# A change to a kernel

A Trainium2 kernel in raw Bass. Each change is traced through the code before it is run; then its result is given, and at the end why.

## The inputs

From the reference program:

~~~python
D_MODEL = 1024
BATCH = 1
SEQ = 512
DEPTH = 1
MEM_LEN = 256
HEAD_DIM = 64
ATTN_WIDTH = D_MODEL // 2
N_Q_HEADS = ATTN_WIDTH // HEAD_DIM
N_KV_HEADS = N_Q_HEADS // 4
Q_PER_KV = N_Q_HEADS // N_KV_HEADS
WINDOW = 128
BLOCK = 128
CONV_CH = D_MODEL // 4
CONV_WIDTH = 31
MEM_WIDTH = D_MODEL // 4
N_MEM_HEADS = MEM_WIDTH // HEAD_DIM
MIX_WIDTH = ATTN_WIDTH + CONV_CH + MEM_WIDTH
ROPE_THETA = 500000.0
ROPE_DIM = HEAD_DIM // 4
D_FF = 256 * math.ceil(8 * D_MODEL / 3 / 256)
EPS = 1e-6
Q_COLS = N_Q_HEADS * HEAD_DIM
KV_COLS = N_KV_HEADS * HEAD_DIM
GLU_COLS = 2 * CONV_CH
MQ_COLS = N_MEM_HEADS * HEAD_DIM
IN_COLS = Q_COLS + 2 * KV_COLS + GLU_COLS + MQ_COLS
SPLITS = [Q_COLS, Q_COLS + KV_COLS, Q_COLS + 2 * KV_COLS, Q_COLS + 2 * KV_COLS + GLU_COLS]
DEPTH_2 = 2
N_MIXERS = 2
N_HEADS = 16
N_KV_HEADS_2 = 4
GROUP = N_HEADS // N_KV_HEADS_2
IDX_HEADS = 8
IDX_DIM = 64
TOPK_MAX = 256
Q_BLOCK = 128
ROPE_THETA_2 = 10000.0
CONV_WIDTH_2 = 3
NORM_EPS = 1e-6
def setup_inputs(seed=0):
    out = dict(first_inputs(seed))
    for name, value in second_inputs(seed + 1).items():
        if name != "x":
            out[name + "_2"] = value
    return out
def setup_inputs(seed=0):
    import zlib
    import numpy as np
    out = dict(_drawn_inputs(seed))
    spreads = {}
    factors = {'g_q': 7.972,
     'g_k': 7.877,
     'sinks': 64.0,
     'b_dw': 3.859,
     'g_conv_ln': 2.918,
     'b_conv_ln': 8.0,
     'g_mem': 8.0,
     'g_mq': 8.0,
     'g_mk': 8.0,
     'norm1_g_2': 4.602,
     'norm2_g_2': 7.299,
     'attn_q_norm_g_2': 8.0,
     'attn_k_norm_g_2': 8.0,
     'idx_k_ln_g_2': 8.0,
     'idx_k_ln_b_2': 8.0}
    for name, (base, spread) in spreads.items():
        noise = np.random.default_rng([zlib.crc32(name.encode()), seed]).standard_normal(out[name].shape)
        drawn = base * np.exp(spread * noise) if base else spread * noise
        out[name] = __import__('jax').numpy.asarray(drawn.astype(out[name].dtype))
    for name, factor in factors.items():
        out[name] = (out[name] * factor).astype(out[name].dtype)
    return out
~~~

## The kernel

This version passes the check below. Parts that the changes do not touch are left out, as marked.

~~~python
import math
from contextlib import ExitStack
import concourse.bass as bass
from concourse import mybir
P = 128
T = 512
NT = T // P
D = 1024
KD = D // P
F = 2816
NF = F // P
EPS = 1e-6
# ... lines 13 to 21 left out
END = 229344
HD = 64
NEG = -1e30
TAPS = 31
# ... lines 26 to 38 left out
class Token:
    def __init__(self, sem, value, t):
        self.sem, self.value, self.t = sem, value, t
class Event:
    def __init__(self):
        self.tokens = None
        self.parked = []
# ... lines 46 to 67 left out
class Tasks:
    def __init__(self):
        self.queue, self.n, self.now, self.live = [], 0, 0.0, 0
    def go(self, chain, *args):
        self.live += 1
        self._push(self.now, chain(*args))
# ... lines 74 to 76 left out
    def set(self, event, *tokens):
        event.tokens = list(tokens)
        for gen, need in event.parked:
            self._push(self.now, gen, need)
    def run(self):
# ... lines 82 to 100 left out
        assert not self.live, f"{self.live} chains wait for ever"
class Queue:
    def __init__(self, key, sem, fixed, per, later=0.06):
        self.key, self.sem, self.fixed, self.per, self.later = key, sem, fixed, per, later
        self.count, self.t = 0, 0.0
        self.seen = {}
        self.items = []
    def _waits(self, after):
        out = {}
        start = self.t
        for x in tokens_of(after):
            start = max(start, x.t)
            if x.value > self.seen.get(x.sem, 0):
                self.seen[x.sem] = out[x.sem] = x.value
        return list(out.items()), start
    def add(self, after, fn, n=0, signal=True):
        waits, start = self._waits(after)
        self.t = start + self.fixed + self.per * n
        self.items.append((waits, fn, self.sem if signal else None, 1))
        if not signal:
            return None
        self.count += 1
        return Token(self.sem, self.count, self.t + self.later)
    def dma(self, after, sem, counts, out, in_, n):
        waits, start = self._waits(after)
        self.t = max(self.t, start - 1.4) + n / 3.3e5
        counts[sem] = counts.get(sem, 0) + 16
        self.items.append((waits, lambda e: e.dma_start(out, in_), sem, 16))
        return Token(sem, counts[sem], max(self.t, start) + 2.0)
    def wait(self, after):
        waits, _ = self._waits(after)
        self.items.append((waits, None, None, 0))
    def play(self, e):
        for waits, fn, sem, inc in self.items:
# ... lines 135 to 137 left out
                continue
            ins = fn(e)
            if sem is not None:
                ins.then_inc(sem, inc)
# ... lines 142 to 148 stand in the diff
        self.asked.append(e)
        self._serve()
        yield e
        return e.item, e.tokens
    def give(self, item, *tokens):
        self.free.append((item, list(tokens)))
        self._serve()
    def _serve(self):
        while self.asked and self.free:
            e = self.asked.pop(0)
            e.item, tokens = self.free.pop(0)
            self.tasks.set(e, *tokens)
class Bank:
    def __init__(self, n, i, ap, free):
        self.n, self.i, self.ap, self.free = n, i, ap, free
class Acc:
    def __init__(self, bank, total, width):
        self.bank, self.total, self.width = bank, total, width
# ... lines 167 to 169 left out
        self.tasks, self.ps = tasks, ps
# ... lines 171 to 174 left out
    def take(self, n=1):
        e = Event()
        self.asked.append((e, n))
        self._serve()
        yield e
        return e.item
# ... lines 181 to 196 left out
    def give(self, b, *tokens):
        for j in range(b.i, b.i + b.n):
            self.held[j] = False
            self.done[j] = list(tokens)
        self._serve()
class Unit:
    def __init__(self, key, src, width, lo):
        self.key, self.src, self.width, self.lo = key, src, width, lo
class Stream:
    def __init__(self, k, units):
        self.k, self.units = k, units
# ... lines 208 to 221 left out
    def split(self):
        k = self.k
        for i, u in enumerate(self.units):
            if u.lo == "ada":
                continue
            w, free = yield from self.slots.take()
            yield self.landed[i]
            yield k.act
            raw = k.raw[:, i % NRAW, :u.width]
            hi, lo = k.whi[:, w, :u.width], k.wlo[:, w, :u.width]
            t_hi = k.act.add([self.landed[i], free], lambda e, hi=hi, raw=raw: e.activation(hi, raw, ACT.Copy), u.width)
            k.tasks.go(self.split_lo, i, u, w, raw, hi, lo, t_hi, free)
# ... lines 234 to 252 left out
class Kernel:
    def __init__(self, nc, ctx, io):
        self.nc, self.io = nc, io
        sem = self.sem = lambda name: ctx.enter_context(nc.semaphore(name))
        self.tasks = Tasks()
        self.pe = Queue("pe", sem("s_pe"), 0, 1 / 2400, 0.2)
        self.act = Queue("act", sem("s_act"), 0.17, 0.00083)
        self.dve = Queue("dve", sem("s_dve"), 0.16, 0.00104)
        self.pool = Queue("pool", sem("s_pool"), 0.2, 0.0021)
        self.sp = Queue("sp", None, 0, 0)
        self.counts = {}
        self.s_raw = [sem(f"s_raw{i}") for i in range(NRAW)]
        self.s_x = [sem(f"s_x{i}") for i in range(NT)]
# ... lines 266 to 271 stand in the diff
            size = 4
            for n in shape[1:]:
                size *= n
            o = off[0] if at is None else at
            if at is None:
                off[0] += (size + 31) // 32 * 32
            return nc.alloc_sbuf_tensor_at(name, shape, dt, offset=o)
        self.sb = sb
        self.x = sb("x", [P, NT, D])
        self.xh = sb("xh", [P, KD, T], F32R)
        self.xl = sb("xl", [P, KD, T], F32R)
        self.raw = sb("raw", [P, NRAW, D])
        self.whi = sb("whi", [P, NW, D], F32R)
        self.wlo = sb("wlo", [P, NW, D], F32R)
        self.ident = sb("ident", [P, P])
        self.small = sb("small", [P, NSMALL])
        self.pos = sb("pos", [P, 2 * NT], I32)
        self.cs1 = sb("cs1", [P, 2, NT, 8])
# ... lines 290 to 302 stand in the diff
        self.xn = Slots(self.tasks, xn)
        self.row_tok, self.row_free = {}, {r: [] for r in "ABG"}
# ... lines 305 to 310 stand in the diff
        self.t_mhalf = self.pool.add([], lambda e: e.memset(self.mhalf[:, :], -0.5))
    def sm(self, name, i=None):
        a, b = SMALL[name]
        return self.small[:, a:b] if i is None else self.small[:, a + i:a + i + 1]
# ... lines 315 to 318 left out
    def add(self, after, out, a, b):
        fn = [lambda e: e.tensor_tensor(out, a, b, ALU.add)]
        n = out.free_size()
        return self.soonest(after, (self.dve, fn, n), (self.pool, fn, n))
# ... lines 323 to 331 left out
    def region_alloc(self, at):
        state = [at]
        def o(name, shape, dt=F32):
            size = 4
            for n in shape[1:]:
                size *= n
            t = self.sb(name, shape, dt, at=state[0])
            state[0] += (size + 31) // 32 * 32
            assert state[0] <= END, (name, state[0])
            return t
        o.state = state
        return o
    def mark(self):
        return [Token(q.sem, q.count, q.t) for q in (self.pe, self.act, self.dve, self.pool) if q.count]
    def load_row(self, r, src, after=()):
        e = self.row_tok[r] = Event()
        need = [self.row_free[r], list(after)]
        self.row_free[r] = []
        def load():
            yield need
            t = self.sp.dma(need, self.s_row[r], self.counts, self.row[r][:, :], src.partition_broadcast(P), 4 * P * D)
            self.tasks.set(e, t)
        self.tasks.go(load)
    def load_mod(self, r, l, cc, after=()):
        self.load_row(r, self.mods[6 * l + cc], [self.mod_tok[l, cc], list(after)])
    def mm(self, out, pairs, first, last, after, signal=False):
        tok = None
        n = out.shape[-1]
        n = n if n >= 256 else 4 * n
        for i, (a, b, toks) in enumerate(pairs):
            end = i == len(pairs) - 1
            st, sp = first and i == 0, last and end
# ... lines 364 to 369 left out
    def transposes(self, bank, tiles, after):
        t = None
        for i, a in enumerate(tiles):
            t = self.pe.add([bank.free, after, self.t_ident], lambda e, i=i, a=a: e.transpose(
                bank.ap[:, i * P:i * P + P], a, self.ident[:, :]), P, signal=i == len(tiles) - 1)
        return t
    def split(self, hi, lo, src, after):
        n = hi.free_size()
        t_hi = self.act.add(after, lambda e: e.activation(hi, src, ACT.Copy), n)
        yield t_hi
        t_lo = self.dve.add([after, t_hi], lambda e: e.tensor_tensor(lo, src, hi.bitcast(F32), ALU.subtract), n)
        return [t_hi, t_lo]
    def rstd(self, ms, after):
        n = ms.shape[1]
        t = self.pool.add(after, lambda e: e.tensor_scalar(ms, ms, EPS, None, ALU.add))
        return self.pool.add([t, self.t_mhalf], lambda e: e.tensor_tensor(
            ms, ms, self.mhalf[:, 0:n], ALU.pow), 70 * n + 80)
    def norm(self, tt, shift):
        x = self.x[:, tt, :]
        buf, free = yield from self.xn.take()
        xn = buf[:, :]
        ms, rs = self.stat[:, 0, tt:tt + 1], self.stat[:, 1, tt:tt + 1]
# ... lines 392 to 399 left out
        t = self.dve.add([t_sq, t_rs, self.row_tok["A"]], lambda e: e.scalar_tensor_tensor(
            xn, x, rs, self.row["A"][:, :], ALU.mult, ALU.mult), D)
# ... lines 402 to 407 left out
        cols = slice(tt * P, tt * P + P)
        toks = []
        for half in range(2):
# ... lines 411 to 413 left out
            t_t = self.transposes(bank, [xn[:, k * P:k * P + P] for k in ks], [t])
            yield t_t
            k4 = slice(4 * half, 4 * half + 4)
            src = bank.ap.rearrange("p (k t) -> p k t", k=4)
# ... lines 418 to 441 left out
    def tail(self, tt, c0, bank, tok, scale, shift, before=()):
# ... lines 443 to 456 left out
        banks = {}
# ... lines 458 to 490 left out
    def tok_proj(self, groups, lhs, unit, scale, shift, started=None):
        banks = []
        for _ in range(NT):
# ... lines 494 to 496 left out
        for gi, ks in enumerate(groups):
            end = gi == len(groups) - 1
            for kk, tt in [(kk, tt) for tt in range(NT) for kk in ks] if end else [(kk, tt) for kk in ks for tt in range(NT)]:
                cols = slice(tt * P, tt * P + P)
                ready = self.w.ready[unit(kk)]
                ah, al, split = lhs(kk)
# ... lines 503 to 555 left out
    def down(self, name, groups, h, scale, shift):
        split = {f: Event() for ks in groups for f in ks}
# ... lines 558 to 565 left out
        def split_h(g, free):
            for f in groups[g]:
# ... lines 568 to 570 left out
                toks = yield from self.split(hi, lo, self.ht[:, f, :], [h[f], free])
                self.tasks.set(split[f], toks)
        def started(g, tok):
            self.tasks.set(done[g], tok)
        def run(end):
            for g in range(1, len(groups)):
                self.tasks.go(split_h, g, [end] if g < 3 else [done[g - 2]])
# ... lines 578 to 584 stand in the diff
        for n in (2, 4, 4, 4, 4, 4):
            groups.append(list(range(f0, f0 + n)))
            f0 += n
        split, split_h, run = self.down(name, groups, h, scale, shift)
        self.tasks.go(split_h, 0, m0)
        own = Event()
        def borrow():
            bufs = []
            for _ in range(3):
                bufs.append((yield from self.xn.take()))
            self.tasks.set(own, [b[1] for b in bufs])
            yield [split[f] for f in range(16, NF)]
            for b in bufs:
                self.xn.give(b[0], [split[f] for f in range(16, NF)])
# ... lines 599 to 605 stand in the diff
            self.tasks.set(done, t)
        def times_up(p, j, bank, ends, silu, done):
            f = 2 * p + j
            hf, ps = self.ht[:, f, :], bank.ap[:, T * j:T * j + T]
# ... lines 610 to 613 left out
        def give(bank, events):
            yield events
            self.banks.give(bank, events)
        for p in range(NF // 2):
# ... lines 618 to 620 left out
                for j in range(2):
                    self.tasks.go((gated, times_up)[g], p, j, bank, ends, silu[j], events[j])
                self.tasks.go(give, bank, events)
            if p == 1:
# ... lines 625 to 630 stand in the diff
        o = self.region_alloc(self.at_angles)
        n = NT * 40
        f = [o(f"ang{i}", [P, n]) for i in range(4)]
        iv = [o(f"angi{i}", [P, n], I32) for i in range(2)]
# ... lines 635 to 640 left out
        for i, (c0, m, name) in enumerate(((0, 8, "inv1"), (8, 32, "inv2"))):
            pb = posf[:, NT * i:NT * i + NT].unsqueeze(2).to_broadcast([P, NT, m])
            ib = self.sm(name).unsqueeze(1).to_broadcast([P, NT, m])
# ... lines 644 to 670 left out
        for i, shift in ((0, 0.25), (1, 0.0)):
# ... lines 672 to 686 left out
        self.t_angles = Event()
# ... lines 688 to 707 left out
        _, l, cc, kd = key
# ... lines 709 to 745 left out
    def head_norm(self, src, n, y, ms, tok, free, between=None):
        s3 = src.rearrange("p (h d) -> p h d", d=HD)
        y3 = y.rearrange("p (h d) -> p h d", d=HD)
        t = self.act.add([tok, free], lambda e: e.activation(y, src, ACT.Square, scale=HD ** -0.5), n * HD)
        extra = []
        if between:
            extra = yield from between()
        yield t
        t = self.dve.add([t], lambda e: e.tensor_reduce(ms, y3, AX_X, ALU.add), n * HD)
        yield t
        t = self.rstd(ms, [t])
        yield t
        t = self.dve.add([t, extra], lambda e: e.tensor_tensor(
            y3, s3, ms.unsqueeze(2).to_broadcast([P, n, HD]), ALU.mult), n * HD)
        return t
    def twice(self, buf, after):
        return self.dve.add(after, lambda e: e.tensor_copy(buf[:, :, 1, :], buf[:, :, 0, :]), buf.shape[1] * HD // 2)
    def stacked(self, buf, heads, t, dst, free, lo=None):
        bank = yield from self.banks.take()
        n = len(heads)
        yield t
        t_t = self.transposes(bank, [buf[:, h].rearrange("p a d -> p (a d)") for h in heads], [t])
        yield t_t, free
        src = bank.ap[:, :n * P].rearrange("p (h t) -> p h t", t=P)
        t_hi = self.act.add([t_t, free], lambda e: e.activation(dst, src, ACT.Copy), n * P)
        yield t_hi
        if lo is None:
            t_lo = self.dve.add([t_t, t_hi], lambda e: e.tensor_tensor(
                dst[HD:P], src[HD:P], dst[HD:P].bitcast(F32), ALU.subtract), n * P)
        else:
            t_lo = self.dve.add([t_t, t_hi, free], lambda e: e.tensor_tensor(
                lo, src, dst.bitcast(F32), ALU.subtract), n * P)
        self.banks.give(bank, t_hi, t_lo)
        return [t_hi, t_lo], t_t
    def token_proj(self, tt, keys, rows, width, last, xh=None, xl=None, need=None):
        xh = self.xh if xh is None else xh
        xl = self.xl if xl is None else xl
        need = self.xt[tt] if need is None else need
        bank = yield from self.banks.take()
        cols = slice(tt * P, tt * P + P)
        tok = None
        for i, key in enumerate(keys):
            ready = self.w.ready[key]
            yield [ready, need]
            _, wh, wl = ready.item
            for r in range(rows):
                kd = rows * i + r
                if kd >= KD:
                    break
                c = slice(width * r, width * r + width)
                end = r == rows - 1 or kd == KD - 1
                tok = self.mm(
                    bank.ap[:, :width],
                    [(xh[:, kd, cols], wh[:, c], [ready]),
                     (xh[:, kd, cols], wl[:, c], []),
                     (xl[:, kd, cols], wh[:, c], [])],
                    kd == 0, kd == KD - 1, [bank.free, need], signal=end,
                )
            if last:
                self.w.release(key, tok)
            yield self.pe
        return bank, tok
    def attend(self, tiles, t_p, pts, acc, parts, need, read):
        (ph, pl), fp = yield from pts.take()
        bank = yield from self.banks.take()
# ... lines 811 to 820 left out
        pts.give((ph, pl), tok)
        if acc.n == acc.total:
            self.tasks.set(acc.done, tok)
    def attended(self, acc_ev, outs, total, width, hi, lo, free, ys):
        o, _ = yield from outs.take()
        bank = yield from self.banks.take()
        acc = acc_ev.item = Acc(bank, total, width)
        self.tasks.set(acc_ev)
        yield acc.done, free
        src = bank.ap[:, :width].rearrange("p (k t) -> p k t", k=hi.shape[1])
        s = yield from self.split(hi, lo, src, [acc.done, free])
        self.banks.give(bank, s)
# ... lines 833 to 838 stand in the diff
        yield t0
        for name, g, scale in (("q", "gq", HD ** -0.5), ("k", "gk", 1.0)):
            C, S = v["C" + name], v["S" + name]
            t = add(t0, lambda e, g=g, scale=scale: e.tensor_scalar(self.sm(g), self.sm(g), scale, None, ALU.mult), 100)
            gb = self.sm(g).unsqueeze(1)
            add([t], lambda e, C=C, gb=gb: e.tensor_copy(C[:, :, 16:64], gb[:, :, 16:64].to_broadcast([P, NT, 48])), 192)
            for h in range(2):
                a, b = slice(8 * h, 8 * h + 8), slice(8 - 8 * h, 16 - 8 * h)
                add([t], lambda e, C=C, gb=gb, a=a: e.tensor_tensor(
                    C[:, :, a], self.cs1[:, 0], gb[:, :, a].to_broadcast([P, NT, 8]), ALU.mult), 32)
                t1 = add([t], lambda e, S=S, gb=gb, a=a, b=b: e.tensor_tensor(
                    S[:, :, a], self.cs1[:, 1], gb[:, :, b].to_broadcast([P, NT, 8]), ALU.mult), 32)
                if h == 0:
                    add([t1], lambda e, S=S, a=a: e.tensor_scalar(S[:, :, a], S[:, :, a], -1.0, None, ALU.mult), 32)
        t = add(t0, lambda e: e.tensor_scalar(self.sm("gmq"), self.sm("gmq"), HD ** -0.5, None, ALU.mult), 100)
        t = add([t], lambda e: e.tensor_scalar(v["nsink"][:, :], self.sm("sinks"), -1.0, None, ALU.mult), 8)
        self.tasks.set(v["tab"], t)
    def rope16(self, v, tt, y, buf, n, name, after):
        C, S = v["C" + name], v["S" + name]
        out, tmp = buf[:, :, 0, :], buf[:, :, 1, :]
        y3 = y.rearrange("p (h d) -> p h d", d=HD)
        add = self.pool.add
        t = [add(after, lambda e: e.tensor_tensor(
            out, y3, C[:, tt, :].unsqueeze(1).to_broadcast([P, n, HD]), ALU.mult), n * HD)]
        for h in range(2):
            a, b = slice(8 * h, 8 * h + 8), slice(8 - 8 * h, 16 - 8 * h)
            t.append(add(after, lambda e, a=a, b=b: e.tensor_tensor(
                tmp[:, :, a], y3[:, :, b], S[:, tt, a].unsqueeze(1).to_broadcast([P, n, 8]), ALU.mult), n * 8))
        return add(t, lambda e: e.tensor_tensor(out[:, :, 0:16], out[:, :, 0:16], tmp[:, :, 0:16], ALU.add), n * 16)
    def mix(self):
        io, banks, tasks = self.io, self.banks, self.tasks
        pool, act, dve = self.pool, self.act, self.dve
        m0 = [self.mark(), [self.mod_tok[0, cc] for cc in range(6)]]
        yield m0
        o = self.region_alloc(self.region + 8192)
        hp = o("hp", [P, 2, 30 + T])
        cacc = o("cacc", [P, 2, T])
        at_y = o.state[0]
        Y = Slots(tasks, [o(f"mixy{i}", [P, T]) for i in range(2)], m0)
        QR = Slots(tasks, [o(f"mixqr{i}", [P, 8, 2, HD]) for i in range(2)], m0)
        qs1 = o("mixqs1", [P, 8, P], F32R)
# ... lines 880 to 904 stand in the diff
        t = pool.add([m0], lambda e: e.memset(mask[:, :, :], 0.0), 256)
        t = pool.add([t], lambda e: e.affine_select(
            mask[:, 0, :], mask[:, 0, :], [[-1, 256]], ALU.is_ge, NEG, base=0, channel_multiplier=1), 256)
        t = pool.add([t], lambda e: e.affine_select(
# ... lines 909 to 912 left out
        m1, over = Event(), Event()
        def borrow():
            bufs = []
# ... lines 916 to 924 stand in the diff
        tasks.go(borrow)
        y_tok = {(kk, tt): Event() for kk in range(KD) for tt in range(NT)}
        q_end = [Event() for _ in range(NT)]
        t_h = [Event(), Event()]
        first = {}
        def glu(j, ab, at, gb, gt):
# ... lines 931 to 935 left out
            t = dve.add([t, at[j], m0], lambda e: e.tensor_tensor(hp[:, j, 30:30 + T], aa, sig, ALU.mult), T)
# ... lines 937 to 947 left out
        def conv():
            t_c = [None, None]
            yield t_h
            for i in range(TAPS):
                for j in range(2):
                    yield dve
                    src, wc, acc = hp[:, j, i:i + T], self.sm("wdw", TAPS * j + i), cacc[:, j, :]
# ... lines 955 to 964 left out
            def normed(tt):
# ... lines 966 to 968 left out
                src = bank.ap[:, 0:256]
# ... lines 970 to 982 left out
            for j in range(2):
# ... lines 984 to 990 left out
                toks = yield from self.split(self.xh[:, 4 + j, :], self.xl[:, 4 + j, :], ysil[:, j, :], [t, q_end])
# ... lines 992 to 994 left out
        def kv_post(tt, bank, tok):
            y, fy = yield from Y.take()
            ms = st[:, 40 + 8 * tt:48 + 8 * tt]
            vsrc = bank.ap[:, P:2 * P].rearrange("p (g d) -> p g d", d=HD)
            def split_v():
                toks = yield from self.split(vzh[:, tt, 0:3:2, :], vzl[:, tt, 0:3:2, :], vsrc, [tok, m0])
                tasks.set(v_ev[tt], toks, tz)
                return toks
            yield tok
            t = yield from self.head_norm(bank.ap, 8, y[:, :], ms, tok, fy, split_v)
            banks.give(bank, t, v_ev[tt])
            buf, fq = yield from QR.take()
            yield t, v["tab"]
            t_k = self.rope16(v, tt, y[:, 0:P], buf[:, 0:2], 2, "k", [t, fq, v["tab"]])
            y3 = y[:, 256:512].rearrange("p (h d) -> p h d", d=HD)
            t_m = pool.add([t, fq, v["tab"]], lambda e: e.tensor_tensor(
                buf[:, 2:6, 0, :], y3, self.sm("gmq").unsqueeze(1).to_broadcast([P, 4, HD]), ALU.mult), 256)
            Y.give(y, t_k, t_m)
            yield t_k, t_m
            t = self.twice(buf[:, 0:6], [t_k, t_m])
            cols = slice(tt * P, tt * P + P)
            toks, _ = yield from self.stacked(buf, [0, 1], t, kh2[:, :, cols], m0, kl2[:, :, cols])
            tasks.set(k_ev[tt], toks)
# ... lines 1018 to 1075 stand in the diff
            ms = st[:, 84 + 8 * tt:92 + 8 * tt]
            yield tok
            t = yield from self.head_norm(bank.ap, 8, y[:, :], ms, tok, fy)
            banks.give(bank, t)
            buf, fq = yield from QR.take()
            yield t
            t = self.rope16(v, tt, y[:, :], buf, 8, "q", [t, fq, v["tab"]])
            Y.give(y, t)
            yield t
            t = self.twice(buf, [t])
            qs, fs = yield from QS.take()
# ... lines 1087 to 1104 stand in the diff
        acc_ev = {}
        outs = Slots(tasks, range(2))
        def window(tt, g):
            keys = slice(0, 256) if tt == 0 else slice((tt - 1) * P, (tt + 1) * P)
            kt = [k_ev[max(tt - 1, 0)], k_ev[max(tt, 1)]]
            (sb, pb), fr = yield from SP[g].take()
            yield q_ev[tt], kt, s_ev, t_mask
            qs = q_ev[tt].item
            nm, sm = st[:, 116 + 8 * g:120 + 8 * g], st[:, 120 + 8 * g:124 + 8 * g]
            exps = []
            for pair in range(2):
                bank = yield from banks.take()
                for i in range(2):
                    h = 4 * g + 2 * pair + i
                    tok = self.mm(bank.ap[:, 256 * i:256 * i + 256],
                                  [(qs[:, h, :], kh2[:, g, keys], []), (qs[:, h, :], kl2[:, g, keys], [])],
                                  True, True, [bank.free, q_ev[tt], kt])
                yield tok
                for i in range(2):
# ... lines 1124 to 1128 left out
                    exps.append(act.add([t, fr], lambda e, h=h: e.activation(
                        pb[:, h, 0:257], sb[:, h, 0:257], ACT.Exp, bias=nm[:, h:h + 1], scale=-1.0,
                        accum_out=sm[:, h:h + 1]), 480))
# ... lines 1132 to 1151 left out
        def mem_att(pp, h):
# ... lines 1153 to 1162 left out
            nm, sm = st[:, 132 + 4 * side:134 + 4 * side], st[:, 134 + 4 * side:136 + 4 * side]
# ... lines 1164 to 1167 left out
            ex = [act.add([t, fr, s_ev], lambda e, i=i: e.activation(
                pb[:, i, 0:256], s3[:, i, :], ACT.Exp, bias=nm[:, i:i + 1], accum_out=sm[:, i:i + 1]), 480)
# ... lines 1170 to 1172 left out
            t = dve.add([ex], lambda e: e.reciprocal(sm, sm), 60)
            yield t
            t_p = self.weigh([t], pb[:, 0:2, 0:256], sm)
            yield t_p, acc_ev["m", pp, pr]
            read, parts = Event(), []
            for blk in range(2):
                vh = mvh[:, blk, pr, side:side + 2, :].rearrange("p a d -> p (a d)")
                vl = mvl[:, blk, pr, side:side + 2, :].rearrange("p a d -> p (a d)")
                parts.append((vh, vl, slice(256 * blk, 256 * blk + 256)))
            tasks.go(self.attend, [pb[:, i, blk * P:blk * P + P] for blk in range(2) for i in range(2)], t_p, pts,
                     acc_ev["m", pp, pr].item, parts, mv_ev, read)
            yield read
            SP[side].give((sb, pb), read)
# ... lines 1186 to 1201 stand in the diff
            tasks.set(q_end[tt], tok)
            tasks.go(q_post, tt, bank, tok)
            cols = slice(tt * P, tt * P + P)
            acc_ev[tt] = Event()
# ... lines 1206 to 1210 left out
            if tt % 2:
                pp = tt // 2
                cols = slice(2 * pp * P, 2 * pp * P + 2 * P)
# ... lines 1214 to 1226 left out
    def dsa_tables(self, v):
        add = self.pool.add
# ... lines 1229 to 1231 left out
        for name, g, scale in (("q", "gq2", HD ** -0.5), ("k", "gk2", 1.0)):
            C, S = v["C" + name], v["S" + name]
            gb = self.sm(g).unsqueeze(1)
            t = add([v["m0"]], lambda e, g=g, scale=scale: e.tensor_scalar(
                self.sm(g), self.sm(g), scale, None, ALU.mult), 100)
            for h in range(2):
                a, b = slice(32 * h, 32 * h + 32), slice(32 - 32 * h, 64 - 32 * h)
                out.append(add([t, v["m0"]], lambda e, C=C, gb=gb, a=a: e.tensor_tensor(
                    C[:, :, a], cos, gb[:, :, a].to_broadcast([P, NT, 32]), ALU.mult), P))
                t1 = add([t, v["m0"]], lambda e, S=S, gb=gb, a=a, b=b: e.tensor_tensor(
                    S[:, :, a], sin, gb[:, :, b].to_broadcast([P, NT, 32]), ALU.mult), P)
# ... lines 1243 to 1247 left out
    def rope64(self, y, buf, n, C, S, after):
        add = self.pool.add
        y3 = y.rearrange("p (h d) -> p h d", d=HD)
        ts = [add(after, lambda e: e.tensor_tensor(
# ... lines 1252 to 1257 left out
    def rope_plain(self, q, src, out, tt, after):
# ... lines 1259 to 1261 left out
        sb = self.cs2[:, 1, tt, :].unsqueeze(1).to_broadcast([P, n, 32])
        ts = []
# ... lines 1264 to 1274 left out
    def dsa(self):
        banks, tasks = self.banks, self.tasks
        pool, act, dve = self.pool, self.act, self.dve
        m0 = [self.mark(), self.front, [self.mod_tok[1, cc] for cc in range(6)]]
# ... lines 1279 to 1281 left out
        QR = Slots(tasks, [o(f"dsaqr{i}", [P, 8, 2, HD]) for i in range(2)], m0)
# ... lines 1283 to 1288 left out
        st = o("dsast", [P, 152])
        wi = st[:, 120:152]
        Y = Slots(tasks, [(y, st[:, 88 + 8 * i:96 + 8 * i]) for i, y in enumerate(y_bufs)], m0)
        qs0 = o("dsaqs0", [P, 8, T], F32R)
        QS = Slots(tasks, [o(f"dsaqs1{i}", [P, 8, P], F32R) for i in range(2)], m0)
        u0 = o.state[0]
        PB = [o(f"dsaP{i}", [P, 4, T]) for i in range(2)]
        PT = [(o(f"dsapth{i}", [P, T], F32R), o(f"dsaptl{i}", [P, T], F32R)) for i in range(2)]
# ... lines 1297 to 1301 left out
        tz = [pool.add([m0], lambda e, a=a: e.memset(
# ... lines 1303 to 1307 left out
        m1, over = Event(), Event()
# ... lines 1309 to 1318 left out
        def idx_key(tt, bank, tok, read):
            src = bank.ap[:, 256:320]
# ... lines 1321 to 1358 left out
        def give(bank, read):
            yield read
            banks.give(bank, read)
# ... lines 1362 to 1412 left out
            def split_v():
                toks = yield from self.split(vzh[:, tt, :, 0:3:2, :], vzl[:, tt, :, 0:3:2, :], vsrc, [tok, m0])
                tasks.set(v_ev[tt], toks, tz)
                return toks
# ... lines 1417 to 1454 left out
        SP = Slots(tasks, [(PB[i], st[:, 104 + 8 * i:108 + 8 * i], st[:, 108 + 8 * i:112 + 8 * i]) for i in range(2)], idx_ev)
        pts = Slots(tasks, PT, idx_ev)
# ... lines 1457 to 1504 left out
        def attention(tt):
            cols = slice(tt * P, tt * P + P)
            for c in range(2):
                acc_ev = Event()
                k4 = slice(4 * c, 4 * c + 4)
# ... lines 1510 to 1549 left out
    def conv_mixer(self):
        act, dve, banks, tasks = self.act, self.dve, self.banks, self.tasks
        m0 = [self.mark(), [self.mod_tok[1, cc] for cc in range(6)]]
# ... lines 1553 to 1560 left out
        split, split_h, run = self.down("cv", groups, h, "G", True)
# ... lines 1562 to 1594 left out
        def give(bank, events):
            yield events
            banks.give(bank, events)
# ... lines 1598 to 1612 left out
    def play(self):
        sp, pe, act, dve, pool = self.sp, self.pe, self.act, self.dve, self.pool
# ... lines 1615 to 1630 left out
def ffn_units(io, name, lo):
    units = []
    for p in range(NF // 2):
        for m in "gu":
            for kh in range(2):
                units.append(Unit((name, m, p, kh), io[name + m][2 * p + kh], D, lo))
    for f in range(NF):
        units.append(Unit((name, "d", f), io[name + "d"][f], D, lo))
    return units
def with_ada(io, units, l, start, end):
    more = [Unit(("ada", l, cc, kd), io["ada_w"][l, kd * P:kd * P + P, cc * D:cc * D + D], D, "ada")
            for cc in range(6) for kd in range(KD)]
    out, n = [], 0
    for i, u in enumerate(units):
        out.append(u)
        while n < len(more) and (i + 1 - start) * len(more) > n * (end - start):
            out.append(more[n])
            n += 1
# ... lines 1649 to 1657 stand in the diff
    for i in range(2):
        units.append(Unit(("qi", i), io["wqi"][i], D, "dve"))
    units += [Unit(("qk", i), io["wqk"][i, :, :328 * n], 328 * n, "dve") for i, n in enumerate((3, 3, 2))]
    units += [Unit(("kv2", i), io["wkv2"][i], D, "dve") for i in range(4)]
    units += [Unit(("q2", c, i), io["wq2"][4 * c + i], D, "dve") for c in range(2) for i in range(4)]
    units += [Unit(("wo2", c, i), io["wwo2"][4 * c + i], D, "pool") for c in range(2) for i in range(4)]
    units += ffn_units(io, "f3", "dve")
    for p in range(KD // 2):
        units += [Unit(("cv", kind, p, kh), io["wcv"][2 * (4 * "bcu".index(kind) + p) + kh], D, "dve")
                  for kind in "cub" for kh in range(2)]
    units += [Unit(("cv", "d", f), io["wcvo"][f], D, "dve") for f in range(KD)]
    units += ffn_units(io, "f4", "dve")
    return units
def build(nc, io):
    with ExitStack() as ctx:
        k = Kernel(nc, ctx, io)
        k.w = Stream(k, all_units(io))
        k.stored = []
        def load_x(tt):
            t = k.sp.dma([], k.s_x[tt], k.counts, k.x[:, tt, :], io["x"][tt * P:tt * P + P, :], 4 * P * D)
            k.tasks.set(k.x_tok[tt], t)
        def rest():
            for tt in range(2, NT):
                load_x(tt)
            k.t_small = [k.sp.dma([], k.s_small[0], k.counts, k.small[:, :], io["small"], 4 * P * NSMALL),
                         k.sp.dma([], k.s_small[1], k.counts, k.pos[:, :], io["pos"], 4 * P * 8)]
# ... lines 1684 to 1689 stand in the diff
                    if isinstance(src, tuple):
                        k.load_mod(r, *src)
                    else:
# ... lines 1693 to 1699 stand in the diff
            yield from k.dsa()
            yield from k.ffn("f3", "G", True, rows(("G", (0, 5)), ("A", (1, 1)), ("B", (1, 0))))
            yield from k.conv_mixer()
            yield from k.ffn("f4", "G", None, rows(("G", (1, 5))))
        load_x(0)
        load_x(1)
        k.load_row("A", io["g_ffn1"])
        k.tasks.go(k.w.load, rest)
        k.tasks.go(k.w.split)
# ... lines 1709 to 1712 left out
        k.sp.wait(k.stored)
        k.play()
_OUTS = [((1, 512, 1024), "float32")]
def kernel(**inputs):
# ... lines 1717 to 1722 left out
    arrays, io = {}, {}
    def give(name, a):
        a = _np.ascontiguousarray(a)
        arrays[f"in_{name}_dram"] = a
        io[name] = nc.dram_tensor(f"in_{name}_dram", a.shape, _mybir.dt.from_np(a.dtype), kind="ExternalInput").ap()
# ... lines 1728 to 1780 left out
    io["out"] = nc.dram_tensor("out_0_dram", (512, 1024), _mybir.dt.float32, kind="ExternalOutput").ap()
# ... lines 1782 to 1784 left out
~~~

## The check

Each version is built for the chip and then run in the instruction-level simulator with its race detector on. The run must end, and the outputs must be finite and agree with the reference within bounds. A version can fail by a data race, a semaphore race, a deadlock, NaN or inf, wrong values, a read of memory that it has not written, or a refusal by the build. The simulator fills memory that was never written with NaN and refuses most reads of bytes that still belong to an earlier tile.

## Change 1, to the kernel above

~~~diff
--- before.py
+++ after.py
@@ -142,7 +142,7 @@
 class Slots:
     def __init__(self, tasks, items, after=()):
         self.tasks = tasks
-        self.free = [(i, list(after)) for i in items]
+        self.free = [(i, [after]) for i in items]
         self.asked = []
     def take(self):
         e = Event()
@@ -266,6 +266,7 @@
         self.s_row = {r: sem(f"s_row{r}") for r in "ABG"}
         self.s_small = [sem(f"s_small{i}") for i in range(2)]
         self.s_ada = [sem(f"s_ada{i}") for i in range(3)]
+        self.s_mem = [sem(f"s_mem{i}") for i in range(2)]
         self.s_out = [sem(f"s_out{i}") for i in range(NT)]
         off = [16512]
         def sb(name, shape, dt=F32, at=None):
@@ -290,13 +291,15 @@
         self.cs2 = sb("cs2", [P, 2, NT, 32])
         self.stat = sb("stat", [P, 2, NT])
         self.mhalf = sb("mhalf", [P, 16])
+        self.mstat = sb("mstat", [P, 16])
         self.region = off[0]
         self.row = {r: sb(f"row{r}", [P, D]) for r in "ABG"}
         self.hch = sb("hch", [P, 2, T], F32R)
         self.hcl = sb("hcl", [P, 2, T], F32R)
-        at_ht = off[0]
+        at_ht = self.at_ht = off[0]
         self.ht = sb("ht", [P, NF, T])
         self.at_free = off[0]
+        self.at_mem = END - 14336
         xn = [sb(f"xn{i}", [P, D], at=at_ht + (16 + 2 * i) * 4 * T) for i in range(3)]
         assert off[0] <= END, off[0]
         self.banks = Banks(self.tasks, ctx.enter_context(nc.psum_tensor("ps", [P, 4096], F32)))
@@ -305,6 +308,7 @@
         self.x_tok = [Event() for _ in range(NT)]
         self.xt = [Event() for _ in range(NT)]
         self.front = [Event() for _ in range(NT)]
+        self.mem_read = Event()
         t = self.pool.add([], lambda e: e.memset(self.ident[:, :], 1.0))
         self.t_ident = self.pool.add([t], lambda e: e.affine_select(
             self.ident[:, :], self.ident[:, :], [[-1, P]], ALU.is_equal, 0.0, base=0, channel_multiplier=1))
@@ -578,7 +582,7 @@
             yield from self.tok_proj(groups, lambda f: home(f) + (split[f],), lambda f: (name, "d", f),
                                      scale, shift, started)
         return split, split_h, run
-    def ffn(self, name, scale, shift, during=None):
+    def ffn(self, name, scale, shift, during=None, extra=None, kept={}):
         m0 = self.mark()
         h = [Event() for _ in range(NF)]
         groups, f0 = [], 0
@@ -599,7 +603,7 @@
         def gated(p, j, bank, ends, silu, done):
             f = 2 * p + j
             ps = bank.ap[:, T * j:T * j + T]
-            free = [m0, own if f >= 16 else []]
+            free = [m0, own if f >= 16 else [], kept.get(f)]
             yield ends[j], free
             t = self.act.add([ends[j], free], lambda e: e.activation(self.ht[:, f, :], ps, ACT.Silu), T)
             self.tasks.set(silu, t)
@@ -625,6 +629,8 @@
                 self.tasks.go(borrow)
                 if during:
                     during()
+            if p == 3 and extra:
+                yield from extra()
             yield from self.fm([[(name, m, p, kh) for kh in range(2)] for m in "gu"], p == 0, on_done)
         yield from run(self.fm_end)
     def angles(self):
@@ -833,6 +839,86 @@
         outs.give(o)
         for y in ys:
             self.tasks.set(y, s)
+    def mem_setup(self):
+        o = self.region_alloc(self.at_mem)
+        mkh, mkl = (o(n, [P, 4, 256], F32R) for n in ("mkh", "mkl"))
+        mvh, mvl = (o(n, [P, 2, 2, 3, HD], F32R) for n in ("mvh", "mvl"))
+        self.mem_kv = (mkh, mkl, mvh, mvl, [Event(), Event()], [Event(), Event()])
+        self.memh, self.meml = (self.sb(n, [P, KD, 256], F32R, at=self.at_ht + (8 + 4 * i) * 4 * T)
+                                for i, n in enumerate(("memh", "meml")))
+        self.mem_ev = [Event(), Event()]
+        self.mem_buf = [None, None]
+        self.mem_zero = Event()
+        self.sq_ev = [Event(), Event()]
+        for m in range(2):
+            self.tasks.go(self.mem_norm, m)
+        def zero():
+            yield self.t_angles
+            t = [self.pool.add([self.t_angles], lambda e, a=a: e.memset(
+                a[:, :, :, 1, :].rearrange("p a b d -> p (a b) d").bitcast(F32), 0.0), 128) for a in (mvh, mvl)]
+            self.tasks.set(self.mem_zero, t)
+        self.tasks.go(zero)
+    def mem_norm(self, m):
+        buf, free = yield from self.xn.take()
+        mx = buf[:, :]
+        sq = self.ht[:, 8 + 2 * m:10 + 2 * m, :].rearrange("p f t -> p (f t)")
+        ms = self.mstat[:, m:m + 1]
+        yield free
+        t = self.sp.dma([free], self.s_mem[m], self.counts, mx, self.io["mem"][m * P:m * P + P, :], 4 * P * D)
+        yield t
+        yield self.act
+        t2 = self.act.add([t], lambda e: e.activation(sq, mx, ACT.Square, scale=D ** -0.5, accum_out=ms), D + 120)
+        self.tasks.set(self.sq_ev[m], t2)
+        yield t2
+        t3 = self.rstd(ms, [t2])
+        yield t3, self.row_tok["B"]
+        t4 = self.dve.add([t, t2, t3, self.row_tok["B"]], lambda e: e.scalar_tensor_tensor(
+            mx, mx, ms, self.row["B"][:, :], ALU.mult, ALU.mult), D)
+        self.row_free["B"].append(t4)
+        yield t4, self.sq_ev
+        cols = slice(m * P, m * P + P)
+        toks = []
+        for half in range(2):
+            bank = yield from self.banks.take()
+            k4 = slice(4 * half, 4 * half + 4)
+            t = self.transposes(bank, [mx[:, k * P:k * P + P] for k in range(4 * half, 4 * half + 4)], [t4])
+            yield t
+            src = bank.ap.rearrange("p (k t) -> p k t", k=4)
+            s = yield from self.split(self.memh[:, k4, cols], self.meml[:, k4, cols], src, [t, self.sq_ev])
+            self.banks.give(bank, s)
+            toks += s
+        self.mem_buf[m] = (buf, t)
+        self.tasks.set(self.mem_ev[m], toks)
+    def mem_proj(self):
+        for m in range(2):
+            bank, tok = yield from self.token_proj(m, [("mem", i) for i in range(4)], 2, 512, m == 1,
+                                                   self.memh, self.meml, self.mem_ev[m])
+            self.tasks.go(self.mem_post, m, bank, tok)
+        self.tasks.set(self.mem_read, tok)
+    def mem_post(self, m, bank, tok):
+        mkh, mkl, mvh, mvl, mk_ev, mv_ev = self.mem_kv
+        xn, free = self.mem_buf[m]
+        y = xn[:, 0:256]
+        y3 = y.rearrange("p (h d) -> p h d", d=HD)
+        buf = xn[:, 256:768].rearrange("p (h a d) -> p h a d", h=4, a=2)
+        ms = self.mstat[:, 2 + 4 * m:6 + 4 * m]
+        vsrc = bank.ap[:, 256:512].rearrange("p (a b d) -> p a b d", a=2, b=2)
+        def split_v():
+            toks = yield from self.split(mvh[:, m, :, 0:3:2, :], mvl[:, m, :, 0:3:2, :], vsrc, [tok, self.t_angles])
+            self.tasks.set(mv_ev[m], toks, self.mem_zero)
+            return toks
+        yield tok, free, self.t_angles
+        t = yield from self.head_norm(bank.ap[:, 0:256], 4, y, ms, tok, free, split_v)
+        self.banks.give(bank, t, mv_ev[m])
+        yield t
+        t = self.pool.add([t, free], lambda e: e.tensor_tensor(
+            buf[:, :, 0, :], y3, self.sm("gmk").unsqueeze(1).to_broadcast([P, 4, HD]), ALU.mult), 256)
+        yield t
+        t = self.twice(buf, [t])
+        cols = slice(m * P, m * P + P)
+        toks, t_t = yield from self.stacked(buf, range(4), t, mkh[:, :, cols], self.t_angles, mkl[:, :, cols])
+        self.xn.give(xn, t_t)
+        self.tasks.set(mk_ev[m], toks)
     def mix_tables(self, v):
         add = self.pool.add
         t0 = [self.t_angles, self.t_small, v["m0"]]
@@ -880,25 +966,21 @@
         kh2, kl2 = (o(n, [P, 2, T], F32R) for n in ("mixkh", "mixkl"))
         vzh, vzl = (o(n, [P, NT, 3, HD], F32R) for n in ("mixvh", "mixvl"))
         mqs = o("mqs", [P, 4, T], F32R)
-        mkh, mkl = (o(n, [P, 4, 256], F32R) for n in ("mkh", "mkl"))
-        mvh, mvl = (o(n, [P, 2, 2, 3, HD], F32R) for n in ("mvh", "mvl"))
+        mkh, mkl, mvh, mvl, mk_ev, mv_ev = self.mem_kv
         mask = o("mixmask", [P, 2, 256])
         v = {"m0": m0, "tab": Event()}
         v["Cq"], v["Ck"] = (o(n, [P, NT, HD]) for n in ("mixCq", "mixCk"))
         v["Sq"], v["Sk"] = (o(n, [P, NT, 16]) for n in ("mixSq", "mixSk"))
         nsink = v["nsink"] = o("nsink", [P, 8])
         st = o("mixst", [P, 160])
-        u0 = o.state[0]
-        memx = [o(f"memx{i}", [P, D]) for i in range(2)]
-        memh, meml = (o(n, [P, KD, 256], F32R) for n in ("memh", "meml"))
-        o.state[0] = u0
         S = [o(f"mixS{g}", [P, 4, 260]) for g in range(2)]
         PB = [o(f"mixP{g}", [P, 4, 260]) for g in range(2)]
         PT = [(o(f"mixpth{i}", [P, T], F32R), o(f"mixptl{i}", [P, T], F32R)) for i in range(2)]
         ysil = self.sb("ysil", [P, 2, T], F32, at=self.region + 8192)
         z = self.sb("mixz", [P, NT, 256], F32, at=at_y)
         qs0 = self.sb("mixqs0", [P, 8, P], F32R, at=self.region + 4096)
-        memsq = [self.sb(f"memsq{m}", [P, D], F32, at=u0 + 8192 + 4096 * m) for m in range(2)]
+        assert o.state[0] <= self.at_mem
+        print("mix free", self.at_mem - o.state[0])
         tz = [pool.add([m0], lambda e: e.memset(hp[:, :, 0:30], 0.0), 30)]
         for a in (vzh, vzl):
             tz.append(pool.add([m0], lambda e, a=a: e.memset(a[:, :, 1, :].bitcast(F32), 0.0), 128))
@@ -916,9 +998,6 @@
             for _ in range(3):
                 bufs.append((yield from self.xn.take()))
             tasks.set(m1, m0, [b[1] for b in bufs])
-            for a in (mvh, mvl):
-                tz.append(pool.add([m1], lambda e, a=a: e.memset(
-                    a[:, :, :, 1, :].rearrange("p a b d -> p (a b) d").bitcast(F32), 0.0), 128))
             yield over
             for b in bufs:
                 self.xn.give(b[0], over)
@@ -1018,58 +1097,6 @@
             toks, t_t = yield from self.stacked(buf, [2, 3, 4, 5], t, mqs[:, :, cols], m1)
             QR.give(buf, t_t)
             tasks.set(mq_ev[tt], toks)
-        mem_ev, mk_ev, mv_ev = ([Event(), Event()] for _ in range(3))
-        def mem_norm(m):
-            yield m1
-            t = self.sp.dma([m1], self.s_x[m], self.counts, memx[m][:, :], io["mem"][m * P:m * P + P, :], 4 * P * D)
-            ms = st[:, 72 + m:73 + m]
-            yield t
-            yield act
-            t2 = act.add([t, m1], lambda e: e.activation(
-                memsq[m][:, :], memx[m][:, :], ACT.Square, scale=D ** -0.5, accum_out=ms), D)
-            yield t2
-            t3 = self.rstd(ms, [t2])
-            yield t3, self.row_tok["B"]
-            t4 = dve.add([t, t3, self.row_tok["B"]], lambda e: e.scalar_tensor_tensor(
-                memx[m][:, :], memx[m][:, :], ms, self.row["B"][:, :], ALU.mult, ALU.mult), D)
-            tasks.set(sq_ev[m], t2, t4)
-            yield t4, sq_ev
-            cols = slice(m * P, m * P + P)
-            toks = []
-            for half in range(2):
-                bank = yield from banks.take()
-                k4 = slice(4 * half, 4 * half + 4)
-                t = self.transposes(bank, [memx[m][:, k * P:k * P + P] for k in range(4 * half, 4 * half + 4)], [t4])
-                yield t
-                src = bank.ap.rearrange("p (k t) -> p k t", k=4)
-                s = yield from self.split(memh[:, k4, cols], meml[:, k4, cols], src, [t, sq_ev])
-                banks.give(bank, s)
-                toks += s
-            tasks.set(mem_ev[m], toks)
-        sq_ev = [Event(), Event()]
-        def mem_post(m, bank, tok):
-            y, fy = yield from Y.take()
-            ms = st[:, 76 + 4 * m:80 + 4 * m]
-            vsrc = bank.ap[:, 256:512].rearrange("p (a b d) -> p a b d", a=2, b=2)
-            def split_v():
-                toks = yield from self.split(mvh[:, m, :, 0:3:2, :], mvl[:, m, :, 0:3:2, :], vsrc, [tok, m1])
-                tasks.set(mv_ev[m], toks, tz)
-                return toks
-            yield tok
-            t = yield from self.head_norm(bank.ap[:, 0:256], 4, y[:, 0:256], ms, tok, fy, split_v)
-            banks.give(bank, t, mv_ev[m])
-            buf, fq = yield from QR.take()
-            yield t
-            y3 = y[:, 0:256].rearrange("p (h d) -> p h d", d=HD)
-            t = pool.add([t, fq], lambda e: e.tensor_tensor(
-                buf[:, 0:4, 0, :], y3, self.sm("gmk").unsqueeze(1).to_broadcast([P, 4, HD]), ALU.mult), 256)
-            Y.give(y, t)
-            yield t
-            t = self.twice(buf[:, 0:4], [t])
-            cols = slice(m * P, m * P + P)
-            toks, t_t = yield from self.stacked(buf, range(4), t, mkh[:, :, cols], m1, mkl[:, :, cols])
-            QR.give(buf, t_t)
-            tasks.set(mk_ev[m], toks)
         QS = Slots(tasks, [qs0, qs1], m0)
         def q_post(tt, bank, tok):
             y, fy = yield from Y.take()
@@ -1087,18 +1114,17 @@
             toks = []
             for half in range(2):
                 h4 = slice(4 * half, 4 * half + 4)
-                s, t_t = yield from self.stacked(buf, range(4 * half, 4 * half + 4), t, qs[:, h4, :], [fs, mem_end])
+                s, t_t = yield from self.stacked(buf, range(4 * half, 4 * half + 4), t, qs[:, h4, :], fs)
                 toks += s
             QR.give(buf, t_t)
             q_ev[tt].item = qs
             tasks.set(q_ev[tt], toks)
-        mem_end = Event()
-        SP = [Slots(tasks, [(S[g], PB[g])]) for g in range(2)]
-        pts = Slots(tasks, PT, [mem_end])
+        SP = [Slots(tasks, [(S[g], PB[g])], m1) for g in range(2)]
+        pts = Slots(tasks, PT, m1)
         s_ev = Event()
         def sinks():
-            yield mem_end, v["tab"]
-            ts = [pool.add([mem_end, v["tab"]], lambda e, g=g: e.tensor_copy(
+            yield m1, v["tab"]
+            ts = [pool.add([m1, v["tab"]], lambda e, g=g: e.tensor_copy(
                 S[g][:, :, 256:257], nsink[:, 4 * g:4 * g + 4].unsqueeze(2)), 4) for g in range(2)]
             tasks.set(s_ev, ts)
         sc_ev = {(tt, g): Event() for tt in range(NT) for g in range(2)}
@@ -1186,16 +1212,9 @@
         yield from self.fm([[("u", g, kh) for kh in range(2)] for g in range(2)], True, on_u)
         self.load_row("A", io["g_ffn2"])
         tasks.go(conv)
-        for m in range(2):
-            tasks.go(mem_norm, m)
         for tt in range(NT):
             bank, tok = yield from self.token_proj(tt, [("kvm", i) for i in range(4)], 2, 512, tt == NT - 1)
             tasks.go(kv_post, tt, bank, tok)
-        for m in range(2):
-            bank, tok = yield from self.token_proj(m, [("mem", i) for i in range(4)], 2, 512, m == 1,
-                                                   memh, meml, mem_ev[m])
-            tasks.go(mem_post, m, bank, tok)
-        tasks.set(mem_end, tok)
         tasks.go(sinks)
         for tt in range(NT):
             bank, tok = yield from self.token_proj(tt, [("q", i) for i in range(4)], 2, 512, tt == NT - 1)
@@ -1649,9 +1668,11 @@
     assert n == len(more)
     return out
 def all_units(io):
-    units = with_ada(io, ffn_units(io, "f1", "dve"), 0, 4, 42)
+    units = ffn_units(io, "f1", "dve")
+    units[12:12] = [Unit(("mem", i), io["wmem"][i], D, "dve") for i in range(4)]
+    units = with_ada(io, units, 0, 4, 46)
     units += [Unit(("u", g, kh), io["u"][2 * g + kh], D, "dve") for g in range(2) for kh in range(2)]
-    for n, m in (("kvm", 4), ("mem", 4), ("q", 4)):
+    for n, m in (("kvm", 4), ("q", 4)):
         units += [Unit((n, i), io["w" + n][i], D, "dve") for i in range(m)]
     units += [Unit(("wo", c, i), io["wwo"][4 * c + i], D, "pool") for c in range(2) for i in range(4)]
     units += with_ada(io, ffn_units(io, "f2", "dve"), 1, 6, 42)
@@ -1684,6 +1705,8 @@
             k.ada_setup()
             k.ada_begin(0)
             k.tasks.go(k.angles)
+            k.load_row("B", io["g_mem"])
+            k.mem_setup()
         def rows(*which):
             def load():
                 for r, src in which:
@@ -1693,7 +1716,7 @@
                         k.load_row(r, src)
             return load
         def main():
-            yield from k.ffn("f1", 0.5, False, rows(("A", io["g_mix"]), ("B", io["g_mem"])))
+            yield from k.ffn("f1", 0.5, False, rows(("A", io["g_mix"])), k.mem_proj, {f: k.mem_read for f in range(8, 16)})
             yield from k.mix()
             k.ada_begin(1)
             yield from k.ffn("f2", 0.5, True, rows(("A", (0, 1)), ("B", (0, 0))))
~~~

### Trace

1. The diff, in order.
 - `Slots` stores `[after]` in place of `list(after)`.
 - New semaphores `s_mem[0..1]`; new tile `mstat` (64 bytes); `at_ht`; `at_mem = END - 14336`; event `mem_read`.
 - `ffn` gains `extra` (run before `fm` at p == 3) and `kept` (a wait before ht tiles 8..15 are written).
 - New `mem_setup`, `mem_norm`, `mem_proj`, `mem_post` run the memory branch inside f1, using the xn slots, ht tiles 8..15 and `at_mem`.
 - `mix` loses mkh/mkl/mvh/mvl, memx, memh/meml and memsq from its region, so later tiles move down. It asserts against `at_mem`, drops the memory chains and `mem_end`, and puts `m1` on SP, pts and sinks.
 - `all_units` moves the mem units to index 12 of f1; `build` loads row B early and calls `mem_setup`; `main` passes the new arguments.

2. `Slots`: can `[after]` break a list or an Event? Nested lists already occur, as in `free = [m0, own if f >= 16 else []]`, and an Event inside a list is used as in `[tok, m1]`. For SP and pts, window yields `s_ev`, which sinks sets only after m1. That closes it for window. `kept.get(f)` gives None for most f; `tokens_of` is left out, so nothing rests on that.

3. Weight order. Each p uses 4 units, so index 12 is the first unit of p = 3. `extra()` runs before `fm` of p = 3, so mem is consumed between p = 2 and p = 3, matching the stream. `with_ada(..., 4, 46)` spreads 48 units over 42 positions of a list of 44 + 22 + 4 = 70, so its assert holds. token_proj keeps 4 units for both m, as kvm does for its four tiles. Order agrees.

4. xn slots: can mem_norm and borrow deadlock? mem_norm is started in `rest`, which also loads x tiles 2 and 3. `fm` at p = 0 needs those tiles, so both mem_norm requests precede borrow's at p = 1. They hold two of three slots, leaving one for the norms. mem_post gives them back after p = 3, and `own` is needed only at f = 16 (p = 8). No cycle.

5. ht tiles 8..15. memh is 8*256*4 = 8192 bytes, tiles 8..11; meml is tiles 12..15. sq uses tiles 8,9 and 10,11; the splits wait for both `sq_ev`. The gated writes of f = 8..15 wait for `mem_read`, the last PE token of m = 1, and the Trainium skill, "TensorE: Matmul & The Clock Gate", says matmuls complete in program order. m = 0 is thus covered. Closed.

6. mem_post. y is xn[:,0:256] and buf is xn[:,256:768], 4*2*64 = 512 columns. `free` is the PE token of the second transposes, and PE had waited for t4. mstat columns 0,1, 2..5 and 6..9 are disjoint and fit 16. `xn.give(xn, t_t)` follows all uses through the last transpose. s_mem[m] takes one DMA each. Pool touches only SBUF here. Closed.

7. `at_mem`: mkh and mkl 4096 each, mvh and mvl 3072 each, total 14336, which ends exactly at END. Writers wait for `t_angles`. The ada buffers' placement is left out and is not guessed at. The mix assert compares the old end, minus 14336, plus 64, with END - 14336; the old slack cannot be formed because NRAW, NW and NSMALL are left out.

8. Row B and qs0 (region+4096): dropping `mem_end` leaves fs = m0. `mark()` at mix start includes the DVE count past both t4, since mem_proj ran inside f1. Closed.

9. Removing 14336 bytes moves mask, the tables and st. What do they now lie over? Relative to region: rows A, B, G 0..12288, hch and hcl to 20480, ht from 20480. xn starts at ht + 16*2048, so xn0 is 53248..57344, xn1 57344..61440, xn2 61440..65536.
 Mix starts at 8192: hp 4352 → 12544; cacc → 16640; Y → 20736; QR → 28928; qs1 → 33024; kh2/kl2 → 41216; vzh/vzl → 47360; mqs → 55552.
 Before the change, mkh..mvl took 55552..69888 and mask started at 69888, past xn2's end.
 Now mask is 55552..57600, Cq/Ck reach 59648, Sq/Sk 60160, nsink 60192, st 60832, and S runs to 69152. Mask lies on xn0 and xn1; the tables, nsink and st lie on xn1.

10. Which waits guard those writes? mqs, S and PT carry m1, the event that collects all three xn slots: `tasks.set(m1, m0, [b[1] for b in bufs])`. The mask does not: `t = pool.add([m0], lambda e: e.memset(mask[:, :, :], 0.0), 256)`, followed by affine_selects waiting on t. The table writes use `t0 = [self.t_angles, self.t_small, v["m0"]]`. No changed line puts m1 there.

11. Does m0 cover the xn users? m0 is `self.mark()` taken when mix starts, plus the `mod_tok[0, cc]` events; the mark covers only instructions already issued. f1's down ends in tok_proj, whose last group runs tt outermost: tile 3's last matmuls are queued at the very end. Its tail and then its norm (DVE write of xn through `scalar_tensor_tensor(xn, x, rs, ...)`, PE transposes of xn) can only follow that PE token. The launch line is left out, but mix borrows all three slots to form m1 separately from m0, and mix consumes `self.xt[tt]` as events, which fits norms still pending. So tile 3's norm, and likely tile 2's, is issued after the mark.

12. Those four norms go through three slots, and the late ones reach slots 0 or 1. Pool's memset of 2048 bytes at 55552 waits only for m0 and has no dependence on the late norm's DVE write or PE reads. The Trainium skill, "Trainium Architecture — The Big Picture", says engines are ordered only by semaphores. The two write the same bytes.

13. Weighing. Streams, slots, ht tiles and row B close. The fault is the mask and tables moved onto live xn buffers under m0 alone. The race detector would report it at mix start, ahead of any output comparison. The remaining doubt is whether the left-out lines finish the norms before mix starts. The forecast is a data race.

Verdict before the run: it fails with a data race (chance of passing: 9 in 100).

### Result

The version read memory that it had not written, or went out of bounds.

~~~text
RuntimeError: Attempt to read data for sbuf tensor mixmask_102 (id: 59) accessed memory that's potentially conflicting with
  - xn0_69 (line 279, 
~~~

## Trying a fix

Steps 9 to 12 found this fault. The message, cut after `xn0_69 (line 279,`, refuses a read of `mixmask_102`: `mask` at 55552..57600 shares bytes with `xn0` (53248..57344) and waits only for `m0`. `Cq` to `st` lie on `xn1`. All need a place outside `xn`.

~~~diff
--- before.py
+++ after.py
@@ -966,5 +966,4 @@
         kh2, kl2 = (o(n, [P, 2, T], F32R) for n in ("mixkh", "mixkl"))
         vzh, vzl = (o(n, [P, NT, 3, HD], F32R) for n in ("mixvh", "mixvl"))
-        mqs = o("mqs", [P, 4, T], F32R)
         mkh, mkl, mvh, mvl, mk_ev, mv_ev = self.mem_kv
         mask = o("mixmask", [P, 2, 256])
@@ -974,4 +973,5 @@
         nsink = v["nsink"] = o("nsink", [P, 8])
         st = o("mixst", [P, 160])
+        mqs = o("mqs", [P, 4, T], F32R)
         S = [o(f"mixS{g}", [P, 4, 260]) for g in range(2)]
         PB = [o(f"mixP{g}", [P, 4, 260]) for g in range(2)]
@@ -999,7 +999,8 @@
                 bufs.append((yield from self.xn.take()))
             tasks.set(m1, m0, [b[1] for b in bufs])
-            yield over
+            used = [over, list(y_tok.values())]
+            yield used
             for b in bufs:
-                self.xn.give(b[0], over)
+                self.xn.give(b[0], used)
         tasks.go(borrow)
         y_tok = {(kk, tt): Event() for kk in range(KD) for tt in range(NT)}
~~~

`mask` to `st` take 5280 bytes, 47360..52640, below `xn0`; `mqs` then ends at 60832, where `S` already began, so the total is unchanged. `mqs`, `S`, `PB` and `PT` wait for `m1`. `S` now reaches `xn1` and `xn2`, so their return also waits for every `y_tok`. A `y_tok` that is never set would stop `Tasks.run` at its assert, and the left-out placement of the ada buffers against `at_mem` may hide a second fault. A pass is somewhat more likely than not. Chance of passing: 68 in 100.

The patched version passed the check.

The run confirms that the layout is clear of the refused read; the patched version was not run on a chip. The move cures the fault. The `y_tok` wait guesses at left-out lines that set `over`, and was not tested alone, so the pass does not show that it is needed. "All need a place outside `xn`" is too strong: first writes that wait for `m1`, with the slots returned only after the last uses, would order these bytes as well. "`S` now reaches": the failing version already had it at 60832..69152.

## Why change 1 failed

The check refuses most reads of bytes that still belong to another tile. Before the change, distance alone protected these lines: `mkh`..`mvl` stood between `mqs` and the mask, which began at 69888, past the end of `xn2` at 65536. No wait on the xn slots was needed there.

A chip could be harmed too (not run): the Trainium skill, "Trainium Architecture — The Big Picture", says engines synchronise only through semaphores, so mask data could be overwritten.

The trace in hindsight. Steps 9 to 12 reached the cause and their offsets recount correctly. Step 13 went wrong: "The race detector would report it at mix start, ahead of any output comparison." It weighed the race against the output comparison and left out the ownership check, although the mask is written and then read again by `affine_select` on bytes shared with another named tensor.

Step 12 left out mask readers finding bytes of an xn buffer, which is what the message reports.

Step 11's inference that norms were still pending fits the message but rests on left-out lines. The tables and `st` on `xn1` are the same shift, and the patched version has them clear. It showed no second fault.

To carry over. When a block is removed from a bump-allocated region, recompute each later tile's bytes and check that its first write is ordered after the earlier uses of whatever it now covers, and that the next write of those bytes by their other owner is ordered after its last use. If two named tensors share bytes unordered, weigh the refused read beside the race report.
